# A change to a kernel

A Trainium2 kernel in raw Bass. Each change is traced through the code before it is run; then its result is given, and at the end why.

## The inputs

From the reference program:

~~~python
D_MODEL = 1024
BATCH = 1
SEQ = 512
DEPTH = 1
DEC_BATCH = 8
DEC_SEQ = 4
PAST_LEN = 1024
PAGE_SIZE = 128
HEAD_DIM = 64
N_Q_HEADS = 8
N_KV_HEADS = 2
Q_PER_KV = N_Q_HEADS // N_KV_HEADS
WINDOW = 128
ATTN_BLOCK = 128
ATTN_WIDTH = N_Q_HEADS * HEAD_DIM
KV_WIDTH = N_KV_HEADS * HEAD_DIM
CONV_WIDTH = D_MODEL // 4
CONV_K = 3
N_MEM = 256
N_MEM_HEADS = 4
MEM_WIDTH = N_MEM_HEADS * HEAD_DIM
MIX_WIDTH = ATTN_WIDTH + CONV_WIDTH + MEM_WIDTH
IN_WIDTH = ATTN_WIDTH + 2 * KV_WIDTH + 3 * CONV_WIDTH + MEM_WIDTH
N_EXPERTS = 32
TOP_K = 4
D_FF = D_MODEL
SWIGLU_LIMIT = 7.0
SWIGLU_ALPHA = 1.702
MOE_BLOCK = 128
EPS = 1e-5
ATTN_SCALE = HEAD_DIM ** -0.5
kernel_name = "hybrid_swa_shortconv_memxattn_moe_step"
_drawn_inputs = setup_inputs
def setup_inputs(seed: int = 0) -> dict:
    key = jax.random.key(seed)
    ks = jax.random.split(key, 24)
    f32 = jnp.float32
    win_len = min(WINDOW, PAST_LEN)
    def nrm(k, shape, scale):
        return jax.random.normal(k, shape, f32) * scale
    return {
        'x_prompt': nrm(ks[0], (BATCH, SEQ, D_MODEL), 1.0),
        'x_sample': nrm(ks[1], (DEC_BATCH, DEC_SEQ, D_MODEL), 1.0),
        'mem_prompt': nrm(ks[2], (BATCH, N_MEM, D_MODEL), 1.0),
        'cache_win_k': nrm(ks[3], (DEPTH, DEC_BATCH, win_len, N_KV_HEADS, HEAD_DIM), 1.0),
        'cache_win_v': nrm(ks[4], (DEPTH, DEC_BATCH, win_len, N_KV_HEADS, HEAD_DIM), 1.0),
        'state_conv': nrm(ks[5], (DEPTH, DEC_BATCH, CONV_K - 1, CONV_WIDTH), 1.0),
        'cache_mem_k': nrm(ks[6], (DEPTH, DEC_BATCH, N_MEM, N_MEM_HEADS, HEAD_DIM), 1.0),
        'cache_mem_v': nrm(ks[7], (DEPTH, DEC_BATCH, N_MEM, N_MEM_HEADS, HEAD_DIM), 1.0),
        'g_attn_norm': 1.0 + nrm(ks[8], (DEPTH, D_MODEL), 0.01),
        'w_in': nrm(ks[9], (DEPTH, D_MODEL, IN_WIDTH), D_MODEL ** -0.5),
        'conv_w': nrm(ks[10], (DEPTH, CONV_K, CONV_WIDTH), CONV_K ** -0.5),
        'attn_sinks': nrm(ks[11], (DEPTH, N_Q_HEADS), 0.5),
        'g_mem_norm': 1.0 + nrm(ks[12], (DEPTH, D_MODEL), 0.01),
        'w_mem_kv': nrm(ks[13], (DEPTH, D_MODEL, 2 * MEM_WIDTH), D_MODEL ** -0.5),
        'g_mix_out': 1.0 + nrm(ks[14], (DEPTH, MIX_WIDTH), 0.01),
        'w_out': nrm(ks[15], (DEPTH, MIX_WIDTH, D_MODEL), MIX_WIDTH ** -0.5),
        'g_ffn_norm': 1.0 + nrm(ks[16], (DEPTH, D_MODEL), 0.01),
        'w_router': nrm(ks[17], (DEPTH, D_MODEL, N_EXPERTS), D_MODEL ** -0.5),
        'b_router': nrm(ks[18], (DEPTH, N_EXPERTS), 0.01),
        'w_gate_up': nrm(ks[19], (DEPTH, N_EXPERTS, D_MODEL, 2 * D_FF), D_MODEL ** -0.5),
        'b_gate_up': nrm(ks[20], (DEPTH, N_EXPERTS, 2 * D_FF), 0.01),
        'w_down': nrm(ks[21], (DEPTH, N_EXPERTS, D_FF, D_MODEL), D_FF ** -0.5),
        'b_down': nrm(ks[22], (DEPTH, N_EXPERTS, D_MODEL), 0.01),
        'g_final': 1.0 + nrm(ks[23], (D_MODEL,), 0.01),
    }
def setup_inputs(seed=0):
    import zlib
    import numpy as np
    out = dict(_drawn_inputs(seed))
    spreads = {}
    factors = {'g_mem_norm': 2.885, 'b_gate_up': 8.0, 'b_down': 8.0, 'g_final': 5.795}
    for name, (base, spread) in spreads.items():
        noise = np.random.default_rng([zlib.crc32(name.encode()), seed]).standard_normal(out[name].shape)
        drawn = base * np.exp(spread * noise) if base else spread * noise
        out[name] = __import__('jax').numpy.asarray(drawn.astype(out[name].dtype))
    for name, factor in factors.items():
        out[name] = (out[name] * factor).astype(out[name].dtype)
    return out
~~~

## The kernel

This version passes the check below. Parts that the changes do not touch are left out, as marked.

~~~python
from contextlib import ExitStack
import numpy as np
import concourse.bass as bass
from concourse import mybir
F32 = mybir.dt.float32
F32R = mybir.dt.float32r
I32 = mybir.dt.int32
U32 = mybir.dt.uint32
ALU = mybir.AluOpType
ACT = mybir.ActivationFunctionType
AX = mybir.AxisListType
P = 128
# ... lines 13 to 32 left out
UB = 4
NCH = 6
CHW = 4096
HALVES = 2 * NCH
# ... lines 37 to 39 left out
assert NE % UB == 0 and EXTRA % UB == 0 and HALVES % HBUF == 0
# ... lines 41 to 82 left out
def build(nc, x_prompt, x_sample, mem_prompt, cache_win_k, cache_win_v, win_kT, mem_kT, cache_mem_v,
# ... lines 84 to 87 left out
    with ctx:
# ... lines 89 to 98 left out
        def sem(name):
            if name not in sems:
                sems[name] = ctx.enter_context(nc.semaphore(name))
            return sems[name]
# ... lines 103 to 269 left out
        def counted(n):
            return n if isinstance(n, int) and n < FROM_TABLE else n - (NE - FROM_TABLE)
        def wait(eng, name, value):
            if not isinstance(value, int) or value > 0:
# ... lines 274 to 334 left out
        def half_at(i, last):
            if i < HALVES:
                return (SEQ_LAST if last else SEQ)[i]
            return SEQ[i - HALVES][0] + 1, SEQ[i - HALVES][1]
        def place(n, i):
            return n * HALVES + (2 + i)
# ... lines 341 to 343 left out
        def _(sp):
# ... lines 345 to 444 left out
            def refill(q, expert, used):
                sp.wait_ge(sem("w_used"), used)
                load_chunk(expert, q)
            def refills(n):
                for q in (1, 2, 3, 4):
                    refill(q, n + 1, n * HALVES + (2 * q + 2))
                biases_in(n + 2, n + 2, 0)
                refill(0, n + 2, n * HALVES + HALVES)
                biases_in(n + 2, n + 2, 1)
                refill(5, n + 1, n * HALVES + HALVES + 2)
# ... lines 455 to 468 left out
            for q in (1, 2, 3, 4):
                refill(q, n + 1, n * HALVES + (2 * q + 2))
            refill(5, n + 1, n * HALVES + HALVES + 2)
# ... lines 472 to 481 left out
            sp.wait_ge(sem("w_used"), (NE - 1) * HALVES + 4)
            sp.dma_start(gfin, g_final.rearrange("(a n) -> a n", a=1).broadcast_to([P, D])).then_inc(sem("ld_gf"), 16)
            sp.wait_ge(sem("scattered"), (NE - 1) * 16)
            load_rows()
            store_rows(0)
            with sp.If(flag > 0):
# ... lines 488 to 492 left out
                refill(0, e, n * HALVES + HALVES)
                refill(1, e, (NE - 1) * HALVES + 4)
                refill(2, e, (NE - 1) * HALVES + 6)
                with sp.Fori(0, EXTRA // UB) as it:
                    for u in range(UB):
                        n = it * UB + (NE + u)
                        e = sp.value_load(eid_i[0:1, bass.ds(it * UB + u, 1)], min_val=0, max_val=NE - 1)
                        refill(3, e, n * HALVES - 4)
                        refill(4, e, n * HALVES - 2)
                        f = sp.value_load(eid_i[0:1, bass.ds(it * UB + (u + 1), 1)], min_val=0, max_val=NE - 1)
                        refill(0, f, n * HALVES + 2)
                        biases_in(n + 1, f, 0)
                        refill(5, e, n * HALVES + 2)
                        refill(1, f, n * HALVES + 4)
                        refill(2, f, n * HALVES + 6)
                        biases_in(n + 1, f, 1)
                sp.wait_ge(sem("w_used"), (NE + EXTRA) * HALVES + 2)
                sp.wait_ge(sem("w_low"), (NE + EXTRA) * HALVES + 4)
# ... lines 511 to 513 left out
                sp.wait_ge(sem("scattered"), (NE + EXTRA - 1) * 16)
# ... lines 515 to 518 left out
        def _(pool):
# ... lines 520 to 546 left out
            def bias_rows(n, part):
                pool.wait_ge(sem(("ld_vec_bias0", "ld_mck_bias1")[part]), n * 16 + 32)
                if not isinstance(n, int):
# ... lines 550 to 568 left out
                    pool.wait_ge(sem("conv_done"), 2)
                    pool.wait_ge(sem("ul_ready"), 1)
                    nc.gpsimd.memset(rv_all.bitcast(F32), 0.0).then_inc(sem("rv_clear"), 1)
                    nc.gpsimd.memset(posm, -1.0)
                    nc.gpsimd.memset(gate, 0.0).then_inc(sem("rv_clear"), 1)
                elif j == 2:
                    pool.wait_ge(sem("rv_clear"), 2)
                    nc.gpsimd.tensor_copy(rv_all[:, :, :, 0], c_("tokid").rearrange("p (o j) -> p o j", o=1).broadcast_to([P, NVC, NTT])).then_inc(sem("tables_ready"), 1)
            pool.wait_ge(sem("group_pe"), 2)
            nc.gpsimd.memset(gate3, 0.0).then_inc(sem("zeroed"), 1)
            nc.gpsimd.memset(xg, 0.0).then_inc(sem("zeroed"), 1)
            pool.wait_ge(sem("zeroed"), 2)
            pool.wait_ge(sem("tables_ready"), 1)
            def slots(n, k):
                wait(pool, "info_pe", counted(n) - 1)
                nc.gpsimd.tensor_copy(rv[:, k % 2], rv_all[:, bass.ds(n, 1)].rearrange("p o j c -> p (o j) c")).then_inc(sem("rv_ready"), 1)
                pool.wait_ge(sem("rv_ready"), n)
            for par, n in ((0, 3), (1, 2)):
                pool.wait_ge(sem(f"st_hn{par}"), 16 * n)
            bound = pool.alloc_register("bound")
            pool.wait_ge(sem("eid_zero"), 1)
            none = pool.value_load(eid_i[0:1, EXTRA:EXTRA + 1], min_val=0, max_val=0)
            def table_rows(first, last):
                pool.wait_ge(sem("ld_gffn"), 32)
                pool.wait_ge(sem("slot_rows"), 1)
                pool.reg_add(bound, none, CAP * NE - 1)
                for i in range(first, last):
                    n = ROWS[i // TOPK]
                    nc.gpsimd.indirect_dma_start(
                        slot_tbl[:, :], bass.IndirectOffsetOnAxis(ap=slot_i[0:n, i:i + 1].bitcast(U32), axis=0),
                        slot_row[0:n, i, :], None, bounds_check=bound, oob_is_err=False).then_inc(sem("table"), 16)
            def table_slots(n, k):
                pool.wait_ge(sem("ld_cst"), 32)
                nc.gpsimd.tensor_copy(idx_i[0:CAP, k % UB:k % UB + 1], slot_sb[0:CAP, bass.ds(n, 1), 0])
                nc.gpsimd.tensor_copy(gcol[0:CAP, k % UB:k % UB + 1], slot_sb[0:CAP, bass.ds(n, 1), 1]).then_inc(sem("rv_ready"), 1)
                pool.wait_ge(sem("rv_ready"), n)
            def gather(n, k, table=False):
                if not table:
                    pool.wait_ge(sem("idx_ready"), counted(n) + 1)
                pool.reg_add(bound, none, NT - 1)
                nc.gpsimd.indirect_dma_start(
                    xg[0:CAP, k % 2, :], None, hn_tbl[:, :],
                    bass.IndirectOffsetOnAxis(ap=idx_i[0:CAP, k % UB:k % UB + 1].bitcast(U32), axis=0),
                    bounds_check=bound, oob_is_err=False).then_inc(sem("gathered"), 16)
            def scatter(n, k):
                pool.wait_ge(sem("yrow_ready"), n * 2)
                if isinstance(n, int) and 0 < n <= 3:
                    for j in ((0, 1) if n == 1 else (n,)):
                        pool.wait_ge(sem(f"bias_added{j}"), 16)
                wait(pool, "scattered", n * 16 - 16)
                pool.reg_add(bound, none, NT - 1)
                nc.gpsimd.indirect_dma_start(
                    y_tbl[:, :], bass.IndirectOffsetOnAxis(ap=idx_i[0:CAP, (k - 1) % UB:(k - 1) % UB + 1].bitcast(U32), axis=0),
                    yrow[0:CAP, (k - 1) % 2, :], None,
                    bounds_check=bound, oob_is_err=False, compute_op=ALU.add).then_inc(sem("scattered"), 16)
            def head(m):
                if m:
                    slots(m, 0)
                    gather(m, 0)
                    for part in range(2):
                        bias_rows(m, part)
                slots(m + 1, 1)
                wait(pool, "w_used", (m - 1) * HALVES + 9)
                gather(m + 1, 1)
                if not m:
                    bias_rows(1, 0)
            def period(n, k, last=False, table=False, bare=False, overflow=False):
                old = not (last or table or bare)
                if old:
                    slots(n + 2, k)
                if not isinstance(n, int) or n > 0:
                    scatter(n, k)
                if not last:
# ... lines 642 to 657 stand in the diff
            pool.wait_ge(sem("gates_ready"), 3)
            head(0)
            pool.wait_ge(sem("route_ready"), 1)
            flag = pool.value_load(flag_i[0:1, 0:1], min_val=0, max_val=1)
            for par, n in ((0, 3), (1, 2)):
                pool.wait_ge(sem(f"st_h{par}"), 16 * n)
            def add_bias(j):
                pool.wait_ge(sem("bias_row"), 2 * j + 2)
                pool.reg_add(bound, none, NT - 1)
                nc.gpsimd.indirect_dma_start(
                    y_tbl[:, :], bass.IndirectOffsetOnAxis(ap=row_i[0:ROWS[j], j:j + 1].bitcast(U32), axis=0),
                    bias_row(j)[0:ROWS[j], :], None,
                    bounds_check=bound, oob_is_err=False, compute_op=ALU.add).then_inc(sem(f"bias_added{j}"), 16)
            pool.wait_ge(sem("row_ready"), 1)
            add_bias(0)
            add_bias(1)
            for u in range(2 * UB):
                if u == UB:
                    pool.wait_ge(sem("bias_added4"), 16)
                period(u, u)
            with pool.Fori(2, NE // UB - 1) as it:
                for u in range(UB):
                    period(it * UB + u, u, table=True)
            last_slots = bass.IndirectOffsetOnAxis(ap=idx_i[0:CAP, UB - 1:UB].bitcast(U32), axis=0)
            def rows_last(blocks, times):
                pool.wait_ge(sem("ld_gf"), 16 * times)
                pool.wait_ge(sem("scattered"), (blocks - 1) * 16)
                pool.reg_add(bound, none, NT - 1)
                nc.gpsimd.indirect_dma_start(yl[0:CAP, :], None, y_tbl[:, :], last_slots,
                                             bounds_check=bound, oob_is_err=False).then_inc(sem("ld_yl"), 16)
                for s, j in enumerate(ROW_ORDER):
                    pool.wait_ge(sem("ssf_ready"), NTT * (times - 1) + s + 1)
                    nc.gpsimd.tensor_tensor(rsf[0:ROWS[j], j:j + 1], ssf[0:ROWS[j], j:j + 1], mh[0:ROWS[j], 0:1],
                                            ALU.pow).then_inc(sem("rsf_ready"), 1)
            def last_store(times):
                pool.reg_add(bound, none, NT - 1)
                pool.wait_ge(sem("ssl_ready"), 1)
                nc.gpsimd.tensor_tensor(rsl[0:CAP, 0:1], ssl[0:CAP, 0:1], mh[0:CAP, 0:1], ALU.pow).then_inc(sem("rsl_ready"), 1)
                pool.wait_ge(sem("st_y"), 16 * NTT * times)
                pool.wait_ge(sem("yl_ready"), 1)
                nc.gpsimd.indirect_dma_start(y_out[:, :], last_slots, yl[0:CAP, :], None,
                                             bounds_check=bound, oob_is_err=False).then_inc(sem("st_last"), 16)
            for u in range(UB):
                period(NE - UB + u, u, u == UB - 1, u < 2, u == 2)
            rows_last(NE, 1)
            with pool.If(flag == 0):
                last_store(1)
            with pool.Else():
                head(NE)
                with pool.Fori(0, EXTRA // UB) as it:
                    for u in range(UB):
                        period(it * UB + (NE + u), u, overflow=True)
                rows_last(NE + EXTRA, 2)
                last_store(2)
        @block.scalar
        def _(ac):
            ac.dma_start(cst[:, :], const_dram[:, 0:_C["sbias"][0]]).then_inc(sem("ld_cst"), 16)
            ac.dma_start(vecs[:, :], vectors).then_inc(sem("ld_vec_bias0"), 16)
            for r in range(7):
                ap, n = row_tile(r)
                ac.wait_ge(sem(f"ld_mem{r}" if r < 2 else ld_x(r - 2)), 16)
                wait(ac, "ss_ready", r)
                nc.scalar.activation(junk[0:n], ap, ACT.Square, accum_out=ss7[0:n, r:r + 1]).then_inc(sem("ss_ready"), 1)
            ac.dma_start(sink[:, 0:8], attn_sinks[0:1, :].broadcast_to([P, 8])).then_inc(sem("ld_sm"), 16)
            ac.dma_start(brt[:, :], b_router[0:1, :].broadcast_to([P, NE])).then_inc(sem("ld_sm"), 16)
            ac.dma_start(wr, w_router[0].rearrange("(k p) e -> p k e", p=P)).then_inc(sem("ld_sm"), 16)
            def mem_out(m):
                ac.wait_ge(sem("rs_ready"), m + 1)
                ac.wait_ge(sem("mkv_pe"), m + 1)
                nc.scalar.activation(mkv[:, m, :], banks[4 + m][:, :], ACT.Copy, scale=rs7[:, m:m + 1]).then_inc(sem("mkv_ready"), 1)
            def x_split(r):
                cols = slice((r - 2) * P, (r - 2) * P + row_tile(r)[1])
                ac.wait_ge(sem("xT_ready"), 2 * r + 2)
# ... lines 731 to 934 left out
            gate_exp(NTT - 1, NTT, NSM)
            def high_part(n, i, last=False):
                d, t = half_at(i, last)
                ac.wait_ge(sem(f"chunk{t // 2}"), n * 16 + 16 * (d + 1))
                wait(ac, "w_used", place(n, i) - (HBUF - 1))
                nc.scalar.copy(high_w(i), raw_w(t)).then_inc(sem("w_high"), 1)
            def y_rows(n, k, used):
                ac.wait_ge(sem("w_used"), used)
                if isinstance(n, int) and n == 2:
                    ac.wait_ge(sem("bias_added1"), 16)
                wait(ac, "scattered", n * 16 - 32)
                wait(ac, "rv_ready", n - 1)
                for half in range(2):
                    nc.scalar.activation(yrow[0:CAP, (k - 1) % 2, half * 512:(half + 1) * 512], banks[4 + half][0:CAP, :],
                                         ACT.Copy, scale=gcol[0:CAP, (k - 1) % UB:(k - 1) % UB + 1]).then_inc(sem("yrow_ready"), 1)
            def gate_over(n, fh):
                ac.wait_ge(sem("w_used"), n * HALVES + 4 * fh + 4)
                nc.scalar.activation(gt[0:CAP, fh, :], banks[2 * fh][0:CAP, :], ACT.Relu, bias=limit[0:CAP], scale=-1.0).then_inc(sem("over_ready"), 1)
            def gate_sigmoid(n, fh):
                wait(ac, "glu_ready", n * 2 + (fh - 1))
                ac.wait_ge(sem("over_ready"), n * 2 + (fh + 1))
                nc.scalar.activation(sg[0:CAP, fh, :], gt[0:CAP, fh, :], ACT.Sigmoid, bias=alimit[0:CAP], scale=-ALPHA).then_inc(sem("sig_ready"), 1)
            def act_high(n, fh):
                ac.wait_ge(sem("act_pe"), n * 2 + (fh + 1))
                nc.scalar.copy(aH[:, 4 * fh:4 * fh + 4, :], split(banks[6 + fh][:, 0:4 * CAP], 4)).then_inc(sem("act_high"), 1)
            def x_high(n):
                for half in range(2):
                    ac.wait_ge(sem("xg_pe"), n * 2 + (half + 1))
                    nc.scalar.copy(xH[:, 4 * half:4 * half + 4, :], split(x_bank(half)[:, 0:4 * CAP], 4)).then_inc(sem("x_high"), 1)
            def bias_seed(n, q):
                ac.wait_ge(sem("bias_cast"), n * 4 + (q + 1))
                if not isinstance(n, int) or n > 0:
                    ac.wait_ge(sem("up_ready" if q % 2 else "glu_made"), n * 2 + (q // 2 - 1))
                nc.scalar.copy(banks[q][0:CAP, :], brow[0:CAP, q * 512:(q + 1) * 512]).then_inc(sem("spare_bias_in"), 1)
            def head(m):
                if m:
                    for i in (10, 11, 12):
                        high_part(m - 1, i, True)
                else:
                    ac.wait_ge(sem("pos_pe"), NTT + 2)
                bias_seed(m, 0)
                x_high(m)
                if not m:
                    ac.wait_ge(sem("gate3_pe"), 1)
                    nc.scalar.copy(gate3T[:, 0:4, :], split(banks[4][:, :], 4))
                    nc.scalar.copy(gate3T[:, 4, 0:NSM], banks[5][:, 0:NSM]).then_inc(sem("gate3T_ready"), 1)
                high_part(m - 1, 13, True)
                bias_seed(m, 1)
                high_part(m - 1, 14, True)
                bias_seed(m, 2)
                bias_seed(m, 3)
            def row_squares(j, times):
                n = ROWS[j]
                ac.wait_ge(sem(f"ld_y{j}"), 16 * times)
                wait(ac, "ssf_raw", 7 * (times - 1) + ROW_ORDER.index(j))
                nc.scalar.activation(jf[0:n], yf[0:n, j, :], ACT.Square, accum_out=ssf[0:n, j:j + 1]).then_inc(sem("ssf_raw"), 1)
            def row_root(j, times):
                ac.wait_ge(sem("yf_ready"), NTT * (times - 1) + j + 1)
                ac.wait_ge(sem("rsf_ready"), NTT * (times - 1) + ROW_ORDER.index(j) + 1)
                nc.scalar.activation(yg[j], yg[j], ACT.Copy, scale=rsf[:, j:j + 1]).then_inc(sem("ssf_raw"), 1)
            def last_squares():
                for half in range(2):
                    ac.wait_ge(sem("yl_sum"), half + 1)
                    if half:
                        ac.wait_ge(sem("ssl_raw"), 1)
                    nc.scalar.activation(jf[0:CAP, 0:512], yl[0:CAP, half * 512:(half + 1) * 512], ACT.Square, scale=1.0 / 32,
                                         accum_out=ssl[0:CAP, half:half + 1]).then_inc(sem("ssl_raw"), 1)
            def period(n, k, last=False):
                for i in range(10 if last else HALVES):
                    if i == 0 and (not isinstance(n, int) or n > 0):
                        y_rows(n, k, n * HALVES + 2)
                    if i == 2:
# ... lines 1007 to 1013 stand in the diff
                        gate_sigmoid(n, 1)
                        if late:
                            x_high(n + 1)
                    if not last or i + 3 < 10:
                        high_part(n, i + 3, last)
                    if isinstance(n, int) and n < UB and (i == 1 or i == 0 == n):
                        bias_evict(n + i)
                    if last and i == 5:
                        row_squares(2, 1)
                    if last and i == 6:
                        row_squares(3, 1)
                        row_squares(4, 1)
                    if last and i == 7:
                        act_high(n, 1)
                        row_squares(0, 1)
                        row_squares(1, 1)
                    if i == 4:
                        act_high(n, 0)
                    if i == 6 and not last:
                        bias_seed(n + 1, 0)
                    if i == 8 and not last:
                        act_high(n, 1)
                    if i >= 9 and not last:
                        bias_seed(n + 1, i - 8)
            ac.wait_ge(sem("lg_pe"), NTT)
            ac.wait_ge(sem("sq_pe"), NTT)
            for par, n in ((0, 3), (1, 2)):
                ac.wait_ge(sem(f"st_h{par}"), 16 * n)
                ac.wait_ge(sem(f"st_hn{par}"), 16 * n)
            for i in (10, 11, 12):
                high_part(-1, i, True)
            ac.wait_ge(sem("gates_ready"), 3)
            ac.wait_ge(sem("zeroed"), 1)
            for c, part in enumerate((2, 3, 2)):
                last = nc.scalar.copy(gate3[:, :, c * NE:(c + 1) * NE], rv_all[:, 0:NE, :, part].rearrange("p e j -> p j e"))
            last.then_inc(sem("gate3_ready"), 1)
            def bias_evict(j):
                n = ROWS[j]
                if j >= 2:
                    ac.wait_ge(sem(f"bias_added{0 if j == 2 else j - 1}"), 16)
                for half in range(2):
                    ac.wait_ge(sem("bias_pe"), 2 * j + half + 1)
                    nc.scalar.copy(bias_row(j)[0:n, half * 512:(half + 1) * 512],
                                   bias_bank(j, half)[0:n, :]).then_inc(sem("bias_row"), 1)
            ac.wait_ge(sem("route_ready"), 1)
            flag = ac.value_load(flag_i[0:1, 0:1], min_val=0, max_val=1)
            head(0)
            for u in range(2 * UB):
                period(u, u)
            with ac.Fori(2, NE // UB - 1) as it:
                for u in range(UB):
                    period(it * UB + u, u)
            for u in range(UB):
                period(NE - UB + u, u, u == UB - 1)
            for j in range(2):
                row_root(j, 1)
            with ac.If(flag == 0):
                ac.wait_ge(sem("ssf_raw"), 7)
                last_squares()
            with ac.Else():
                ac.wait_ge(sem("w_used"), NE * HALVES)
                head(NE)
                with ac.Fori(0, EXTRA // UB) as it:
                    for u in range(UB):
                        period(it * UB + (NE + u), u)
                for j in ROW_ORDER:
                    row_squares(j, 2)
                for j in range(2):
                    row_root(j, 2)
                ac.wait_ge(sem("ssf_raw"), 14)
                last_squares()
            ac.wait_ge(sem("st_win"), 32)
            ac.wait_ge(sem("st_out"), 16 * N_OUT_STORES)
        @block.vector
        def _(dv):
# ... lines 1089 to 1433 left out
            def slot_info(n, k, again=True):
                dv.wait_ge(sem("info_pe"), counted(n) + 1)
                wait(dv, "scattered", n * 16 - 48)
# ... lines 1437 to 1518 left out
                    dv.wait_ge(sem("x_high"), n * 2 + (half + 1))
                    v.tensor_tensor(xL[:, hs, :], split(x_bank(half)[:, 0:4 * CAP], 4), xH[:, hs, :], ALU.subtract).then_inc(sem("x_low"), 1)
            def act_low(n, fh):
                hs = slice(fh * 4, fh * 4 + 4)
                dv.wait_ge(sem("act_high"), n * 2 + (fh + 1))
                v.tensor_tensor(aL[:, hs, :], split(banks[6 + fh][:, 0:4 * CAP], 4), aH[:, hs, :], ALU.subtract).then_inc(sem("act_low"), 1)
            def clip_up(n, fh):
                dv.wait_ge(sem("w_used"), n * HALVES + 4 * fh + 4)
                wait(dv, "act_pe", n * 2 + (fh - 1))
                v.tensor_scalar(up[0:CAP, fh, :], banks[2 * fh + 1][0:CAP, :], LIMIT, -LIMIT, ALU.min, ALU.max).then_inc(sem("up_ready"), 1)
            def swiglu(n, fh):
                m = n * 2 + fh
                u, g = up[0:CAP, fh, :], sg[0:CAP, fh, :]
                dv.wait_ge(sem("sig_ready"), m + 1)
                v.scalar_tensor_tensor(out=g, in0=banks[2 * fh][0:CAP, :], scalar=LIMIT, in1=g, op0=ALU.min, op1=ALU.mult).then_inc(sem("glu_made"), 1)
                dv.wait_ge(sem("glu_made"), m + 1)
                dv.wait_ge(sem("up_ready"), m + 1)
                v.scalar_tensor_tensor(out=u, in0=u, scalar=1.0, in1=g, op0=ALU.add, op1=ALU.mult).then_inc(sem("glu_ready"), 1)
            def head(m):
                if m:
                    for i in (10, 11):
                        low_part(m - 1, i, True)
                if not m:
                    slot_info(0, 0, again=False)
                    low_part(m - 1, 10, True)
                else:
                    hot_slots(m, 0)
                    slot_info(m, 0)
                hot_slots(m + 1, 1)
                x_low(m)
                if not m:
                    low_part(m - 1, 11, True)
                low_part(m - 1, 12, True)
                low_part(m - 1, 13, True)
                slot_info(m + 1, 1)
            def row_means(j, times):
                n = ROWS[j]
                dv.wait_ge(sem("ssf_raw"), 7 * (times - 1) + ROW_ORDER.index(j) + 1)
                v.tensor_scalar(ssf[0:n, j:j + 1], ssf[0:n, j:j + 1], 1.0 / D, EPS, ALU.mult, ALU.add).then_inc(sem("ssf_ready"), 1)
            def row_scale(j, times):
                n = ROWS[j]
                dv.wait_ge(sem("rsf_ready"), NTT * (times - 1) + ROW_ORDER.index(j) + 1)
                v.scalar_tensor_tensor(out=yf[0:n, j, :], in0=yf[0:n, j, :], scalar=rsf[0:n, j:j + 1], in1=gfin[0:n],
                                       op0=ALU.mult, op1=ALU.mult).then_inc(sem("yf_ready"), 1)
            def row_weights(j, times):
                dv.wait_ge(sem("ld_gf"), 16 * times)
                dv.wait_ge(sem(f"ld_y{j}"), 16 * times)
                v.tensor_tensor(yg[j], yf[:, j, :], gfin, ALU.mult).then_inc(sem("yf_ready"), 1)
            def rows_final(times):
                row_scale(2, times)
                row_means(0, times)
                row_scale(3, times)
                row_means(1, times)
                row_scale(4, times)
            def last_rows(times):
                dv.wait_ge(sem("ld_yl"), 16 * times)
                dv.wait_ge(sem("w_used"), NE * HALVES + (times - 1) * (EXTRA * HALVES + 2))
                if times == 1:
                    dv.wait_ge(sem("rv_ready"), NE - 1)
                for half in range(2):
                    cols = slice(half * 512, (half + 1) * 512)
                    v.scalar_tensor_tensor(out=yl[0:CAP, cols], in0=banks[4 + half][0:CAP, :], scalar=gcol[0:CAP, UB - 1:UB], in1=yl[0:CAP, cols],
                                           op0=ALU.mult, op1=ALU.add).then_inc(sem("yl_sum"), 1)
                dv.wait_ge(sem("ssl_raw"), 2)
                v.scalar_tensor_tensor(out=ssl[0:CAP, 0:1], in0=ssl[0:CAP, 0:1], scalar=EPS, in1=ssl[0:CAP, 1:2],
                                       op0=ALU.add, op1=ALU.add).then_inc(sem("ssl_ready"), 1)
                dv.wait_ge(sem("rsl_ready"), 1)
                v.scalar_tensor_tensor(out=yl[0:CAP, :], in0=yl[0:CAP, :], scalar=rsl[0:CAP, 0:1], in1=gfin[0:CAP],
                                       op0=ALU.mult, op1=ALU.mult).then_inc(sem("yl_ready"), 1)
            def period(n, k, last=False, table=False, bare=False):
                old = not (last or table or bare)
                for i in range(10 if last else HALVES):
# ... lines 1591 to 1597 stand in the diff
                    if i == (7 if last else 9):
                        act_low(n, 1)
                    if last and i == 7:
                        row_means(3, 1)
                        row_means(4, 1)
                    if i == 10 and old:
                        slot_info(n + 2, k + 2)
                    if not last or i + 2 < 10:
                        low_part(n, i + 2, last)
                    if i == 0 and old:
                        hot_slots(n + 2, k)
                    if isinstance(n, int) and n == 0 and i == 4:
                        table_keys()
                    if isinstance(n, int) and n == 0 and i == 8:
                        table_tops()
                    if isinstance(n, int) and n == 1 and i in (1, 4, 7, 10):
                        table_gates(i // 3)
                    if i == 2:
                        swiglu(n, 0)
                    if i == 4:
                        act_low(n, 0)
                    if i == 6:
                        swiglu(n, 1)
                        if late:
                            x_low(n + 1)
                    if last and i == 6:
                        row_means(2, 1)
                        row_weights(0, 1)
                        row_weights(1, 1)
            head(0)
            for u in range(2 * UB):
                period(u, u)
            with dv.Fori(2, NE // UB - 1) as it:
                for u in range(UB):
                    period(it * UB + u, u, table=True)
            for u in range(UB):
                period(NE - UB + u, u, u == UB - 1, u < 2, u == 2)
            rows_final(1)
            with dv.If(flag == 0):
                last_rows(1)
            with dv.Else():
                dv.wait_ge(sem("w_used"), NE * HALVES)
                head(NE)
                with dv.Fori(0, EXTRA // UB) as it:
                    for u in range(UB):
                        period(it * UB + (NE + u), u)
                dv.wait_ge(sem("gathered"), (NE + EXTRA + 2) * 16)
                row_means(2, 2)
                row_weights(0, 2)
                row_weights(1, 2)
                row_means(3, 2)
                row_means(4, 2)
                rows_final(2)
                last_rows(2)
        @block.tensor
        def _(pe):
            mm, tr = nc.tensor.matmul, nc.tensor.transpose
            def spare(count, bank, tile):
                for _ in range(count):
                    mm(bank[:, 0:P], tile, tile, start=True, stop=True)
            pe.wait_ge(sem("spare_bias_in"), 1)
            spare(8, banks[7], kvr[:, 0, 0:P])
            pe.wait_ge(sem("ld_cst"), 16)
            def rows_T(r):
                ap, n = row_tile(r)
                if r < 2:
                    pe.wait_ge(sem(f"ld_mem{r}"), 16)
                else:
                    pe.wait_ge(sem("xn_ready"), r - 1)
                    pe.wait_ge(sem("xT_ready"), 2 * r - 2)
                for half in range(2):
                    for k in range(4):
# ... lines 1670 to 2041 left out
            def x_rows(n, k):
                pe.wait_ge(sem("gathered"), n * 16 + 16)
                if isinstance(n, int) and n in (0, NE):
                    pe.wait_ge(sem("gcol_ready"), counted(n) + 1)
                if not isinstance(n, int) or n > 0:
                    pe.wait_ge(sem("act_low"), n * 2 - (0 if isinstance(n, int) and n == NE else 1))
# ... lines 2048 to 2052 left out
            def act_rows(n, fh, overflow=False):
                pe.wait_ge(sem("glu_ready"), n * 2 + (fh + 1))
                if fh == 0 and overflow:
                    pe.wait_ge(sem("gcol_ready"), counted(n + 2))
                elif fh == 0:
                    pe.wait_ge(sem("gcol_ready"), min(n + 2, FROM_TABLE) if isinstance(n, int) else FROM_TABLE)
                for q in range(4):
                    last = tr(banks[6 + fh][:, q * CAP:(q + 1) * CAP], up[0:CAP, fh, q * P:(q + 1) * P], ident[0:CAP, 0:CAP])
                last.then_inc(sem("act_pe"), 1)
            def products(bank, high, low, wh, wl, stop, start=False):
                mm(bank, high, wh, start=start, stop=False, skip_group_check=True)
                mm(bank, low, wh, start=False, stop=False, skip_group_check=True)
                return mm(bank, high, wl, start=False, stop=stop, skip_group_check=True)
            def gate_up(n, i, last, k):
                d, t = half_at(i, last)
                q = t // 2
                bank = banks[q][0:CAP, :]
                if t % 2 == 0:
                    pe.wait_ge(sem("spare_bias_in"), (n + d) * 4 + (q + 2))
                pe.wait_ge(sem("w_low"), place(n, i) + 1)
                wh, wl = split(high_w(i), 4), split(low_w(t), 4)
                for c in range(4):
                    kk = (t % 2) * 4 + c
                    ins = products(bank, xH[:, kk, :], xL[:, kk, :], wh[:, c, :], wl[:, c, :], kk == KD - 1)
                ins.then_inc(sem("w_used"), 1)
            def down(n, i, last, middle=None):
                t = half_at(i, last)[1]
                f0 = (t - 8) * 2
                if f0 % 4 == 0:
                    pe.wait_ge(sem("act_low"), n * 2 + (f0 // 4 + 1))
                pe.wait_ge(sem("w_low"), place(n, i) + 1)
                wh, wl = split(high_w(i), 2), split(low_w(t), 2)
                for c in range(2):
                    for dh in range(2):
                        cols = slice(dh * 512, (dh + 1) * 512)
                        ins = products(banks[4 + dh][0:CAP, :], aH[:, f0 + c, :], aL[:, f0 + c, :], wh[:, c, cols], wl[:, c, cols],
                                       f0 + c == KD - 1, f0 + c == 0)
                    if c == 0 and middle:
                        act_rows(n, 1)
                ins.then_inc(sem("w_used"), 1)
            def gate_rows():
                pe.wait_ge(sem("gate3_ready"), 1)
                for j in range(4):
                    tr(banks[4][:, j * P:(j + 1) * P], gate3[:, j, :], ident)
                tr(banks[5][:, 0:NSM], gate3[0:NSM, 4, :], ident[0:NSM, 0:NSM]).then_inc(sem("gate3_pe"), 1)
            def bias_term(j):
                n = ROWS[j]
                pe.wait_ge(sem("gate3T_ready"), 1)
                for half in range(2):
                    mm(bias_bank(j, half)[0:n, :], gate3T[:, j, 0:n], bias_r[:, half * 512:(half + 1) * 512],
                       start=True, stop=True).then_inc(sem("bias_pe"), 1)
            def head(m):
                if m:
                    info(m, 0)
                x_rows(m, 0)
                if not m:
                    gate_rows()
                pe.wait_ge(sem("x_low"), m * 2 + 2)
                gate_up(m - 1, 10, True, 0)
                gate_up(m - 1, 11, True, 0)
                info(m + 1, 1)
            def period(n, k, last=False, table=False, bare=False, overflow=False):
                early = n if isinstance(n, int) and n < UB else None
                if early == 0:
                    bias_term(0)
                if early is not None:
                    pe.wait_ge(sem("gcol_ready"), early + 2)
                    bias_term(early + 1)
                gate_up(n, 0, last, k)
                gate_up(n, 1, last, k)
                gate_up(n, 2, last, k)
                gate_up(n, 3, last, k)
                if early is not None:
                    pe.wait_ge(sem("bias_row"), 2 * early + 4)
# ... lines 2127 to 2133 stand in the diff
                down(n, 6, last)
                if late:
                    x_rows(n + 1, k + 1)
                down(n, 7, last, middle=last)
                if not last:
                    pe.wait_ge(sem("x_low"), n * 2 + 4)
                    gate_up(n, 8, last, k + 1)
                    act_rows(n, 1)
                    gate_up(n, 9, last, k + 1)
                    if not (table or bare):
                        info(n + 2, k)
                down(n, 8 if last else 10, last)
                down(n, 9 if last else 11, last)
            pe.wait_ge(sem("pad_rows"), 1)
            pe.wait_ge(sem("hot_ready"), 1)
            for j in range(NTT):
                last = mm(banks[6][0:CAP, 416:418], hot[:, 0, j, :], rv_all[:, 0, j, 0:2], start=(j == 0), stop=(j == NTT - 1))
            last.then_inc(sem("pos_pe"), 1)
            spare(5, banks[1], ident)
            pe.wait_ge(sem("gates_ready"), 3)
            pe.wait_ge(sem("idx_ready"), 1)
            for j in range(NTT):
                last = mm(banks[6][0:CAP, 416:420], hot[:, 0, j, :], rv_all[:, 0, j, :], start=(j == 0), stop=(j == NTT - 1))
            last.then_inc(sem("info_pe"), 1)
            spare(8, banks[1], ident)
            pe.wait_ge(sem("route_ready"), 1)
            flag = pe.value_load(flag_i[0:1, 0:1], min_val=0, max_val=1)
            for q in range(4):
                last = mm(banks[q][0:CAP, :], bias_r[:, 0:CAP], bias_r[:, 0:512], start=True, stop=True)
            last.then_inc(sem("pos_pe"), 1)
            head(0)
            for u in range(2 * UB):
                period(u, u)
            with pe.Fori(2, NE // UB - 1) as it:
                for u in range(UB):
                    period(it * UB + u, u, table=True)
            for u in range(UB):
                period(NE - UB + u, u, u == UB - 1, u < 2, u == 2)
            with pe.If(flag > 0):
                head(NE)
                with pe.Fori(0, EXTRA // UB) as it:
                    for u in range(UB):
                        period(it * UB + (NE + u), u, overflow=True)
W_START = {0: 0, 1: 128, 2: 256, 3: 384, 8: 512, 13: 640, 4: 768, 5: 896, 9: 1024, 10: 1152, 11: 1280, 12: 1408, 6: 1536, 7: 1664}
W_COLS = np.concatenate([W_START[t] + np.arange(P) for t in (8, 0, 1, 2, 3, 13, 6, 7, 9, 11, 10, 12, 4, 5)])
def laid_out(x):
    cols = lambda a: a.reshape(-1, P).T
    heads = lambda a: a.reshape(2, 4, HD, -1).transpose(1, 0, 2, 3).reshape(512, -1)
    w_in, w_out, g_mix = x["w_in"][0], x["w_out"][0], x["g_mix_out"][0]
    return {
        "x_prompt": x["x_prompt"], "x_sample": x["x_sample"], "mem_prompt": x["mem_prompt"],
        "cache_win_k": x["cache_win_k"], "cache_win_v": x["cache_win_v"],
        "win_kT": x["cache_win_k"][0].transpose(2, 3, 0, 1).reshape(P, NB, WIN),
        "mem_kT": x["cache_mem_k"][0].transpose(2, 3, 0, 1).reshape(2, P, NB, NMEM).transpose(1, 0, 2, 3),
        "cache_mem_v": x["cache_mem_v"],
        "vectors": np.concatenate([cols(x["g_attn_norm"]), cols(x["g_mem_norm"]),
                                   cols(np.concatenate([heads(g_mix[:512, None])[:, 0], g_mix[512:]])),
                                   cols(x["conv_w"]), cols(x["state_conv"]), cols(x["g_ffn_norm"])], axis=1),
        "w_in": np.concatenate([heads(w_in.T[:512]).T, w_in[:, 512:]], axis=1)[:, W_COLS].reshape(KD, P, 7, 256).transpose(2, 1, 0, 3).reshape(7, P, KD * 256),
        "attn_sinks": x["attn_sinks"], "w_mem_kv": x["w_mem_kv"],
        "w_out": np.concatenate([heads(w_out[:512]), w_out[512:]], axis=0),
        "g_ffn": x["g_ffn_norm"], "w_router": x["w_router"], "b_router": x["b_router"],
        "w_gate_up": x["w_gate_up"].reshape(NE, KD, P, 2, 512, 2).transpose(0, 3, 5, 2, 1, 4).reshape(NE * 4, P, CHW),
        "w_down": x["w_down"].reshape(NE, 2, 4, P, D).transpose(0, 1, 3, 2, 4).reshape(NE * 2, P, CHW),
        "biases": np.concatenate([x["b_gate_up"].reshape(NE, 2, 512, 2).transpose(0, 1, 3, 2).reshape(NE, 2 * D),
                                  x["b_down"].reshape(NE, D)], axis=1),
        "g_final": x["g_final"],
    }
_OUTS = [(NT, D), (1, 1, WIN, 2, HD), (1, 1, WIN, 2, HD), (1, 1, 2, 256), (1, 1, NMEM, 4, HD),
         (1, 1, NMEM, 4, HD), (1, NB, WIN, 2, HD), (1, NB, WIN, 2, HD), (1, NB, 2, 256)]
def kernel(**inputs):
    import concourse.bacc as bacc
# ... lines 2206 to 2218 left out
~~~

## The check

Each version is built for the chip and then run in the instruction-level simulator with its race detector on. The run must end, and the outputs must be finite and agree with the reference within bounds. A version can fail by a data race, a semaphore race, a deadlock, NaN or inf, wrong values, a read of memory that it has not written, or a refusal by the build. The simulator fills memory that was never written with NaN and refuses most reads of bytes that still belong to an earlier tile.

## Change 1, to the kernel above

~~~diff
--- before.py
+++ after.py
@@ -642,16 +642,16 @@
                     if overflow:
                         bias_rows(n + 1, 0)
                     bias_rows(n + 1, 1)
-                    pool.wait_ge(sem("w_used"), n * HALVES + 9)
+                    pool.wait_ge(sem("w_used"), n * HALVES + 10)
+                if isinstance(n, int) and 0 < n < UB:
+                    pool.wait_ge(sem("scattered"), n * 16)
+                    add_bias(n + 1)
                 if table:
                     table_slots(n + 2, k + 2)
                 if old or table:
                     gather(n + 2, k + 2, table)
                 if old and not overflow or table:
                     bias_rows(n + 2, 0)
-                if isinstance(n, int) and 0 < n < UB:
-                    pool.wait_ge(sem("scattered"), n * 16)
-                    add_bias(n + 1)
                 if old and isinstance(n, int) and 2 <= n < 7:
                     table_rows(4 * (n - 2), 4 * (n - 1))
             gather(0, 0)
@@ -1007,7 +1007,7 @@
                         gate_over(n, 0)
                         gate_sigmoid(n, 0)
                     if i == 6:
-                        late = isinstance(n, int) and n == 1
+                        late = not isinstance(n, int) or n > 0
                         gate_over(n, 1)
                         if not last and not late:
                             x_high(n + 1)
@@ -1591,7 +1591,7 @@
                     if i == 2:
                         clip_up(n, 0)
                     if i == 6:
-                        late = isinstance(n, int) and n == 1
+                        late = not isinstance(n, int) or n > 0
                         clip_up(n, 1)
                         if not last and not late:
                             x_low(n + 1)
@@ -2127,7 +2127,7 @@
                 gate_up(n, 4, last, k)
                 act_rows(n, 0, overflow)
                 gate_up(n, 5, last, k)
-                late = isinstance(n, int) and n == 1
+                late = not isinstance(n, int) or n > 0
                 if not last and not late:
                     x_rows(n + 1, k + 1)
                 wait(pe, "yrow_ready", n * 2)
~~~

### Trace

1. The hunks in order.
 - Pool, wait: the `w_used` wait before the gather goes from `n * HALVES + 9` to `+ 10`.
 - Pool, move: the `scattered` wait and `add_bias(n + 1)` for n = 1..3 go ahead of `table_slots`, `gather(n + 2)` and `bias_rows(n + 2, 0)`. They touch `bound`, `y_tbl` and `bias_added{j}`.
 - ACT: `late` goes from n == 1 to every n > 0 and every register n; it moves `x_high(n + 1)`.
 - DVE: the same for `x_low(n + 1)`.
 - PE: the same for `x_rows(n + 1, k + 1)`, which moves behind `down(n, 6, last)`.

2. The wait of +10. NCH = 6, so HALVES = 12. `head(0)` on PE makes two `gate_up` calls, so `w_used` stands at 12n + 2 when period n begins. Items 0 to 6 bring it to 12n + 9 and item 7 to 12n + 10. Does item 7 need something Pool issues after this wait? `down(n, 7)` needs `w_low` and `act_low`. The late `x_rows(n + 1)` in front of it needs `gathered` at 16(n + 2), and `gather(n + 1)` went out in period n - 1 (in `head(0)` for n = 0). No cycle arises from the later count.

3. The moved `add_bias`. For n = 1 it waits `scattered` >= 16, which `scatter(1)` in the same period supplies, and `bias_row` >= 2·2 + 2 = 6. ACT's `bias_evict(2)` makes the fifth and sixth increments, after `bias_added0` and `bias_pe`. PE's `bias_term(2)` waits `gcol_ready` >= 3 at the head of period 1, for slot 2, whose preparation precedes the postponed gather of slot 3. The register is also safe: `gather` runs its own `pool.reg_add(bound, none, NT - 1)`, and the value is the same.

4. Middle trips. For n = 8, late `x_rows(9)` waits `gathered` >= 160; that is ten gathers, 0 to 9, the tenth issued by period 7. Its `act_low` wait is 2·9 - 1 = 17, supplied by `act_low(8, 0)` at DVE i == 4, ahead of `x_low(9)` at i == 6. ACT performs `act_high(8, 0)` at i == 4, also before its `x_high(9)`. PE then meets `x_low` >= 20 before `gate_up(n, 8)`. The chain runs forward. The bank behind `x_bank` is in lines left out.

5. The last period, n = NE - 1 = 31, `last=True`. The early form is guarded by `if not last and not late`. Is the late form guarded too? PE has `if late:` and then `x_rows(n + 1, k + 1)`; ACT has `if late:` and `x_high(n + 1)`; DVE has `if late:` and `x_low(n + 1)`. None tests `last`. With the old condition, n == 1 only, that never mattered. Now `31 > 0` makes `late` true, so PE calls `x_rows(32, 4)`.

6. What does `x_rows(32)` wait for? Its first line is `pe.wait_ge(sem("gathered"), n * 16 + 16)`, that is 33·16 = 528. Gathers issued by Pool: 0 directly, 1 in `head(0)`, 2 to 9 in periods 0 to 7, 10 to 29 in the loop over 8..27, 30 and 31 in periods 28 and 29. Period 30 is `bare` and period 31 is `last`, so neither gathers. The total is 32 gathers, 512. PE stops 16 short, with `w_used` at 31·12 + 9 = 381.

7. Can a 33rd gather still come? Only Pool's `head(NE)` in the `Else` branch issues it.
 - With flag == 0, Pool takes `last_store(1)`, which waits `ssl_ready`. DVE cannot supply it: it is held in `x_low(32)` on `x_high` >= 65, and ACT is held in `x_high(32)` on `xg_pe` >= 65.
 - With flag > 0, `gather(32, 0)` waits `idx_ready` at `counted(32) + 1`. The overflow `slot_info(32, 0)` is in DVE's `head(NE)`, behind `dv.wait_ge(sem("w_used"), NE * HALVES)` = 384. PE stands at 381, so that branch is closed also.

8. ACT's block explains the same knot from its side: `x_high(32)` at i == 6 stands before `row_squares(0, 1)` and `row_squares(1, 1)` at i == 7, so `ssf_raw` stops early and Pool's `rows_last(NE, 1)` stalls on `ssf_ready`.

9. Weighing. The unguarded `late` in the last period is certain on every schedule and for both values of the flag: PE, ACT and DVE wait for rows of an expert block 32 that is never gathered. The earlier changes showed no unordered access in the printed lines; the only part out of sight is the bank of `x_bank`, whose late use n == 1 already had. The forecast is a hang in the last period.

Verdict before the run: it deadlocks (chance of passing: 3 in 100).

### Result

The version deadlocked.

~~~text
DeadlockException: Deadlock detected!
simulate(): machine quiescent with 15 timeline(s) still parked — deadlock:
  Core 0: DVE waits for ACT, ACT waits for PE, PE waits for PL, PL waits for DVE.
  The program has branches, so an instruction said to be still to come may never run.
  Core 0: DVE is stuck at I-6437 (TensorTensor, kernel.py:1520): x_high (Sem227) is 64 and must be >= 65. ACT I-3867 (TensorCopy
~~~

## Trying a fix

Step 5 found it: late ignores last. The DVE line, `x_high` 64 against 65, is `x_low(32)` in period 31, waiting for the rows of step 6. The message is cut inside ACT's entry. All three engines' conditions need the guard, keeping the other late placements.

~~~diff
--- before.py
+++ after.py
@@ -1008,5 +1008,5 @@
                         gate_sigmoid(n, 0)
                     if i == 6:
-                        late = not isinstance(n, int) or n > 0
+                        late = not last and (not isinstance(n, int) or n > 0)
                         gate_over(n, 1)
                         if not last and not late:
@@ -1592,5 +1592,5 @@
                         clip_up(n, 0)
                     if i == 6:
-                        late = not isinstance(n, int) or n > 0
+                        late = not last and (not isinstance(n, int) or n > 0)
                         clip_up(n, 1)
                         if not last and not late:
@@ -2128,5 +2128,5 @@
                 act_rows(n, 0, overflow)
                 gate_up(n, 5, last, k)
-                late = not isinstance(n, int) or n > 0
+                late = not last and (not isinstance(n, int) or n > 0)
                 if not last and not late:
                     x_rows(n + 1, k + 1)
~~~

Period 31 now skips both forms on PE, ACT and DVE, so no wait for block 32 remains there; `head(NE)` still prepares it on overflow. Every other late period has its gather. The +10 wait orders `gather(n + 2)` behind the late `x_rows(n + 1)`, which closes a race on `gathered`. The left-out bank of `x_bank` and refill details remain a risk, though period 1 already ran this order. Chance of passing: 88 in 100.

The patched version passed the check.

The run confirms that guarding `late` in all three blocks cures the hang; not run on a chip. The moved `add_bias`, the +10 wait and the late order of periods 1 to 30 stay. Only period 31 gives up the late calls, which had no rows to take. The three guards were tested together. The race on `gathered` that the +10 wait is said to close is read from the order of the waits: no printed run pairs the wider late order with +9. Whether the overflow branch ran is not shown. No other printed place needs the mend.

## Why change 1 failed

The rule is in the code: a wait cannot be met when its missing increments sit behind the engines that wait, or on a branch that is not taken. Before the change, `n == 1` itself kept the last period off the bare `if late:`, while the early calls had `not last`. The knot is in the program's own waits, not in the checker, so a chip would hang too; not run.

The trace in hindsight. Steps 5 and 6 decided it; the counts 528, 512 and 381 hold. Step 7 is false in "With flag == 0, Pool takes `last_store(1)`": `rows_last(NE, 1)` comes before the branch and already stalls there on `ssf_ready` >= 1, so Pool enters neither branch. Step 8 names that stall but blames `row_squares(0, 1)` and `row_squares(1, 1)` at i == 7. `row_squares(3, 1)` and `row_squares(4, 1)` are also behind `x_high(32)`, and the stalled first count is DVE's `row_means(2, 1)` behind `x_low(32)`. Step 3 on slot preparation and step 4 on `x_bank` rested on left-out lines, so step 9 is false in calling that bank "the only part out of sight". The patched version keeps the moved `add_bias`, the +10 wait and the late order, and its pass settles those doubts in the simulator for the path that ran.

To carry over. When a condition that picks between two placements of a call is widened from one iteration to many, check that neither placement is reached in an iteration for which the producer supplies nothing, and count the producer's increments for the final index.
